# A change to a kernel

A Trainium2 kernel in Tile for eight cores. Each change is traced through the code before it is run; then its result is given, and at the end why.

## The inputs

From the reference program:

~~~python
D_MODEL = 1024
BATCH = 1
SEQ = 512
DEPTH = 2
CHUNK = 64
MIX_WIDTH = D_MODEL
SSM_WIDTH = MIX_WIDTH // 2
SSM_GROUP_CH = 16
SSM_GROUPS = SSM_WIDTH // SSM_GROUP_CH
SSM_STATE = 64
DT_MIN = 1e-3
DT_MAX = 1e-1
ATTN_WIDTH = MIX_WIDTH - SSM_WIDTH
HEAD_DIM = 64
N_HEADS = ATTN_WIDTH // HEAD_DIM
Q_BLOCK = 128
IN_WIDTH = SSM_WIDTH + 3 * ATTN_WIDTH + N_HEADS
PEER_HEADS = 8
PEER_N_KEYS = 128
PEER_EXPERTS = PEER_N_KEYS * PEER_N_KEYS
PEER_TOPK = 16
PEER_QUERY_DIM = 128
PEER_HALF = PEER_QUERY_DIM // 2
PEER_BLOCK = 128
RMS_EPS = 1e-6
kernel_name = "hybrid_s5_fox_peer_trunk"
~~~

The reference program's inputs, by name, type and shape, before any split over the cores:

~~~text
x: bfloat16 [1, 512, 1024]
norm1_g: bfloat16 [2, 1024]
w_in: bfloat16 [2, 1024, 2056]
ssm_lambda_re: bfloat16 [2, 32, 64]
ssm_lambda_im: bfloat16 [2, 32, 64]
ssm_log_dt: bfloat16 [2, 32]
ssm_b_re: bfloat16 [2, 32, 64, 16]
ssm_b_im: bfloat16 [2, 32, 64, 16]
ssm_c_re: bfloat16 [2, 32, 16, 64]
ssm_c_im: bfloat16 [2, 32, 16, 64]
ssm_d: bfloat16 [2, 32, 16]
ssm_w_glu: bfloat16 [2, 512, 512]
ssm_b_glu: bfloat16 [2, 512]
fox_b_f: bfloat16 [2, 8]
g_ssm_out: bfloat16 [2, 512]
g_attn_out: bfloat16 [2, 512]
w_o: bfloat16 [2, 1024, 1024]
norm2_g: bfloat16 [2, 1024]
peer_w_q: bfloat16 [2, 1024, 1024]
peer_keys: bfloat16 [2, 8, 2, 128, 64]
peer_u: bfloat16 [2, 16384, 1024]
peer_v: bfloat16 [2, 16384, 1024]
norm_f: bfloat16 [1024]
~~~

## The kernel

This version passes the check below. Parts that the changes do not touch are left out, as marked.

~~~python
import math
import concourse.bass as bass
from concourse import mybir
F32 = mybir.dt.float32
BF = mybir.dt.bfloat16
U32 = mybir.dt.uint32
ALU = mybir.AluOpType
ACTF = mybir.ActivationFunctionType
AX = mybir.AxisListType
RG = [list(range(8))]
EPS = 1e-6
NEG = -1e30
MAGIC = 12582912.0
TWO_PI_LO = 6.2831850
def input_shard_spec():
    m = ("core_a", "core_b", "hbm")
    return {
        "x": (None, m, None),
        "ssm_lambda_re": (None, m, None),
        "ssm_lambda_im": (None, m, None),
        "ssm_log_dt": (None, m),
        "ssm_b_re": (None, m, None, None),
# ... lines 23 to 30 left out
def kernel(tc, ins, outs):
    nc = tc.nc
    V, S, G, T = nc.vector, nc.scalar, nc.gpsimd, nc.tensor
    out = outs[0]
    from contextlib import ExitStack
    with ExitStack() as es:
        const = es.enter_context(tc.sbuf_pool(name="const", bufs=1))
        wts = es.enter_context(tc.sbuf_pool(name="wts", bufs=1))
        ssm = es.enter_context(tc.sbuf_pool(name="ssm", bufs=1))
        big = es.enter_context(tc.sbuf_pool(name="big", bufs=1))
        pmm = es.enter_context(tc.psum_pool(name="pmm", bufs=4))
        ptr = es.enter_context(tc.psum_pool(name="ptr", bufs=2))
        pac = es.enter_context(tc.psum_pool(name="pac", bufs=1))
        def mm_t(name="mm"):
            return pmm.tile([128, 512], F32, tag="mm", name=name)
        def tr_t(dtype, name="tr"):
            return ptr.tile([128, 512 if dtype == F32 else 1024], dtype, tag="tr", name=name)
        def ac_t(name="ac"):
            return pac.tile([128, 1024], F32, tag="ac", name=name)
        def gather(dst, src, pat, kind="rearrange"):
            pairs = list(zip(dst, src, pat))
            with tc.collective(replica_groups=RG, shared_outs=[d[:] for d in dst], sems=1) as cc:
                (sem,) = cc.sems
                tot = 0
                for d, s_, p_ in pairs:
                    tot += cc.remote_dma_broadcast_einops(d[:], s_[:], remote_sem=sem, **{kind: p_})
                cc.wait_inc(sem, tot, acquire=[d[:] for d in dst])
        pid = nc.sync.partition_id()
        identf = const.tile([128, 128], F32, name="identf")
        G.memset(identf[:], 1.0)
        G.affine_select(identf[:], identf[:], pattern=[[-1, 128]], compare_op=ALU.is_equal, fill=0.0, base=0, channel_multiplier=1)
        identb = const.tile([128, 128], BF, name="identb")
        V.tensor_copy(identb[:], identf[:])
        iota_n = const.tile([128, 128], BF, name="iota_n")
        G.iota(iota_n[:], pattern=[[1, 128]], base=0, channel_multiplier=0, allow_small_or_imprecise_dtypes=True)
        cmask = const.tile([128, 128], F32, name="cmask")
        G.memset(cmask[:], 0.0)
        G.affine_select(cmask[:], cmask[:], pattern=[[-1, 128]], compare_op=ALU.is_ge, fill=NEG, base=0, channel_multiplier=1)
        neghalf = const.tile([128, 1], F32, name="neghalf")
        G.memset(neghalf[:], -0.5)
        ones_c = const.tile([128, 1], F32, name="ones_c")
        G.memset(ones_c[:], 1.0)
        ones_b = const.tile([1, 128], BF, name="ones_b")
        G.memset(ones_b[:], 1.0)
        sg = const.tile([128, 1], F32, name="sg")
        G.memset(sg[0:64, :], 1.0)
        G.memset(sg[64:128, :], -1.0)
        selb = const.tile([128, 4, 64], BF, name="selb")
        G.memset(selb[:], 0.0)
        sel1 = const.tile([128, 16], F32, name="sel1")
# ... lines 81 to 83 left out
        wpl = const.tile([128, 4, 240], BF, name="wpl")
# ... lines 85 to 87 left out
        h = big.tile([64, 1024], F32, name="h0", tag="h", bufs=2)
        xb = const.tile([64, 1024], BF, name="xb")
        nc.sync.dma_start(out=xb[:], in_=ins["x"][0, :, :])
        V.tensor_copy(h[:], xb[:])
        grow = const.tile([48, 128], BF, name="grow")
# ... lines 93 to 99 left out
        gains = const.tile([128, 48], F32, name="gains")
        V.tensor_copy(gains[:], gp[:, 0:48])
        fb = const.tile([128, 2], BF, name="fb")
        nc.sync.dma_start(out=fb[64:65, :], in_=ins["fox_b_f"][:].rearrange("l o -> o l"))
        fbf = const.tile([128, 2], F32, name="fbf")
        V.tensor_copy(fbf[64:65, :], fb[64:65, :])
        COS = ssm.tile([128, 8, 64], F32, name="COS")
        SIN = ssm.tile([128, 8, 64], F32, name="SIN")
        SSIN = ssm.tile([128, 8, 64], F32, name="SSIN")
        DEC = ssm.tile([128, 8, 64], F32, name="DEC")
        MT = ssm.tile([128, 8, 128], F32, name="MT")
        Q1 = ssm.tile([128, 8, 8, 16], F32, name="Q1")
        Q2 = ssm.tile([128, 8, 8, 16], F32, name="Q2")
        WT = ssm.tile([128, 8, 128], F32, name="WT")
        WT2 = ssm.tile([128, 8, 128], F32, name="WT2")
        with tc.sbuf_pool(name="pre", bufs=1) as pre:
            lam = pre.tile([8, 2, 128], BF, name="lam")
# ... lines 117 to 119 left out
            dd = pre.tile([8, 16], BF, name="dd")
            nc.sync.dma_start(out=dd[:], in_=ins["ssm_d"][:].rearrange("l g h -> (l g) h"))
            dd8 = pre.tile([8, 8, 16], BF, name="dd8")
            V.tensor_copy(dd8[:], dd[:].unsqueeze(1).to_broadcast([8, 8, 16]))
            ldt = pre.tile([128, 8], BF, name="ldt")
            nc.sync.dma_start(out=ldt[:], in_=ins["ssm_log_dt"][:].rearrange("l g -> (l g)").unsqueeze(0).to_broadcast([128, 8]))
            X1b = pre.tile([128, 8, 16], BF, name="X1b")
            X2b = pre.tile([128, 8, 16], BF, name="X2b")
# ... lines 128 to 130 left out
            CN = pre.tile([64, 2, 2, 2, 64], BF, name="CN")
# ... lines 132 to 140 left out
            lrli = pre.tile([128, 24], F32, name="lrli")
            V.tensor_copy(lrli[:], pp[:, 0:24])
            lr, li, dcol = lrli[:, 0:8], lrli[:, 8:16], lrli[:, 16:24]
            CT1 = pre.tile([128, 8, 16], F32, name="CT1")
            CT2 = pre.tile([128, 8, 16], F32, name="CT2")
# ... lines 146 to 152 left out
            X1 = pre.tile([128, 8, 16], F32, name="X1")
            X2 = pre.tile([128, 8, 16], F32, name="X2")
            V.tensor_copy(X1[:], X1b[:])
            V.tensor_copy(X2[:], X2b[:])
            dt = pre.tile([128, 8], F32, name="dt")
            S.activation(dt[:], ldt[:], ACTF.Exp)
            lrd = pre.tile([128, 8], F32, name="lrd")
            V.tensor_tensor(lrd[:], lr, dt[:], op=ALU.mult)
            tu = pre.tile([128, 8], F32, name="tu")
            V.tensor_tensor(tu[:], li, dt[:], op=ALU.mult)
            V.tensor_scalar(tu[:], tu[:], 1.0 / (2 * math.pi), None, op0=ALU.mult)
            def frac(dst, src, shape):
                t = pre.tile(shape, F32, tag="fr%d" % len(shape), name="fr")
                V.tensor_scalar(t[:], src, MAGIC, MAGIC, op0=ALU.add, op1=ALU.subtract)
                V.tensor_tensor(dst, src, t[:], op=ALU.subtract)
            frac(tu[:], tu[:], [128, 8])
            ix = pre.tile([128, 81], F32, name="ix")
# ... lines 170 to 173 left out
            t8 = pre.tile([128, 8], F32, name="t8")
            V.tensor_scalar(t8[:], tu[:], 8.0, None, op0=ALU.mult)
            frac(t8[:], t8[:], [128, 8])
            ang = pre.tile([128, 2, 8, 81], F32, name="ang")
            def outer(dst, vec, lo, hi):
                n = hi - lo
                V.tensor_tensor(dst, vec.unsqueeze(2).to_broadcast([128, 8, n]), ix[:, lo:hi].unsqueeze(1).to_broadcast([128, 8, n]), op=ALU.mult)
# ... lines 181 to 186 left out
            mag = pre.tile([128, 8, 17], F32, name="mag")
# ... lines 188 to 194 left out
            Pi = pre.tile([128, 8, 17], F32, name="Pi")
            Pr = pre.tile([128, 8, 17], F32, name="Pr")
            V.tensor_tensor(Pi[:], mag[:], ang[:, 0, :, 0:17], op=ALU.mult)
            V.tensor_tensor(Pr[:], mag[:], ang[:, 1, :, 0:17], op=ALU.mult)
            sPi = pre.tile([128, 8, 17], F32, name="sPi")
            V.tensor_scalar(sPi[:], Pi[:], sg[:, 0:1], None, op0=ALU.mult)
            sc = pre.tile([128, 8, 8], F32, name="sc")
# ... lines 202 to 218 left out
            Bb1 = pre.tile([128, 8, 16], F32, name="Bb1")
            Bb2 = pre.tile([128, 8, 16], F32, name="Bb2")
            tb = pre.tile([128, 8, 16], F32, name="tb")
# ... lines 222 to 227 left out
            Vp = pre.tile([128, 8, 15, 16], F32, name="Vp")
            G.memset(Vp[:], 0.0)
            tq = pre.tile([128, 8, 8, 16], F32, name="tq")
            SH = [128, 8, 8, 16]
            def pw(t, lo):
                return t[:, :, lo : lo + 8].unsqueeze(3).to_broadcast(SH)
            def hb(t):
                return t[:].unsqueeze(2).to_broadcast(SH)
            V.tensor_tensor(Vp[:, :, 0:8, :], pw(Pr, 9), hb(Bb1), op=ALU.mult)
# ... lines 237 to 245 left out
            for l in range(2):
# ... lines 247 to 259 left out
                S.copy(w2[:, :, 0, :], pv[:, :, 1, :])
                S.copy(w2[:, :, 1, :], pv[:, :, 0, :])
        work = es.enter_context(tc.sbuf_pool(name="work", bufs=1, reuse_waits="tile"))
        two = es.enter_context(tc.sbuf_pool(name="two", bufs=2, reuse_waits="tile"))
        oh = es.enter_context(tc.sbuf_pool(name="oh", bufs=4, reuse_waits="tile"))
        uv_ = es.enter_context(tc.sbuf_pool(name="uv", bufs=16, reuse_waits="tile"))
        def rstd_of(ssq, n, scale, name):
            t = two.tile([64, 1], F32, tag="rs", bufs=6, name=name)
            V.tensor_scalar(t[:], ssq, scale, EPS, op0=ALU.mult, op1=ALU.add)
            r = two.tile([64, 1], F32, tag="rs", bufs=6, name=name + "r")
            G.tensor_tensor(r[:], t[:], neghalf[0:64, :], op=ALU.pow)
            return r
        def sumsq(src, n):
            junk = work.tile([64, 1024], BF, tag="junk", name="junk")
            a = two.tile([64, 1], F32, tag="ssq", bufs=4, name="ssq")
            S.activation(junk[:, 0:n], src, ACTF.Square, accum_out=a[:])
            return a
        def trans8(src, gcol, hl):
            p = tr_t(F32)
            for k in range(8):
                T.transpose(p[:, 64 * k : 64 * k + 64], src[:, 128 * k : 128 * k + 128], identf[0:64, 0:64])
            t = work.tile([128, 8, 64], F32, tag="trt", name="trt")
            V.tensor_tensor(t[:], p[:].rearrange("p (k t) -> p k t", k=8), gains[:, gcol : gcol + 8].unsqueeze(2).to_broadcast([128, 8, 64]), op=ALU.mult)
            S.copy(hl[:, 0], t[:])
            V.tensor_tensor(hl[:, 1], t[:], hl[:, 0], op=ALU.subtract)
        for l in range(2):
            wi = wts.tile([128, 8, 4, 64], BF, tag="wi", name="wi")
            for b_, off in enumerate((1024, 512, 0, 1536)):
                nc.sync.dma_start(out=wi[:, :, b_, :], in_=ins["w_in"][l, :, bass.ds(pid * 64 + off, 64)].rearrange("(k p) c -> p k c", p=128))
            wf = wts.tile([128, 8, 1], BF, tag="wf", name="wf")
            nc.sync.dma_start(out=wf[:], in_=ins["w_in"][l, :, bass.ds(pid + 2048, 1)].rearrange("(k p) c -> p k c", p=128))
            wkf = wts.tile([128, 8, 65], BF, tag="wkf", name="wkf")
            V.tensor_copy(wkf[:, :, 0:64], wi[:, :, 0, :])
            V.tensor_copy(wkf[:, :, 64:65], wf[:])
            wglu = wts.tile([128, 4, 512], BF, tag="wglu", name="wglu")
            nc.sync.dma_start(out=wglu[:], in_=ins["ssm_w_glu"][l].rearrange("(k p) c -> p k c", p=128))
            bglu = wts.tile([1, 512], BF, tag="bglu", name="bglu")
            nc.sync.dma_start(out=bglu[:], in_=ins["ssm_b_glu"][l].unsqueeze(0))
            wo = big.tile([128, 8, 1024], BF, tag="wo", name="wo")
            nc.sync.dma_start(out=wo[:], in_=ins["w_o"][l].rearrange("(k p) c -> p k c", p=128))
            kn = wts.tile([128, 8, 2, 64], BF, tag="kn", name="kn")
            nc.sync.dma_start(out=kn[:], in_=ins["peer_keys"][l].rearrange("h a n d -> n h a d"))
            kbd = wts.tile([128, 8, 2, 128], BF, tag="kbd", name="kbd")
            G.memset(kbd[:], 0.0)
            pk = tr_t(BF)
            for hh in range(8):
                T.transpose(pk[:, 128 * hh : 128 * hh + 128], kn[:, hh].rearrange("n a d -> n (a d)"), identb[:])
            pkv = pk[:].rearrange("p (h n) -> p h n", h=8)
            V.tensor_copy(kbd[0:64, :, 0, :], pkv[0:64])
            V.tensor_copy(kbd[64:128, :, 1, :], pkv[64:128])
            UT, VT = [], []
            for e in range(16):
                ur = two.tile([128, 1024], BF, tag="ur", name="ur")
                nc.sync.dma_start(out=ur[:], in_=ins["peer_u"][l, 128 * e : 128 * e + 128, :])
                pu = tr_t(BF)
                for k in range(8):
                    T.transpose(pu[:, 128 * k : 128 * k + 128], ur[:, 128 * k : 128 * k + 128], identb[:])
                ut = uv_.tile([128, 8, 128], BF, tag="uv", name="ut")
                nc.any.tensor_copy(ut[:].rearrange("p k c -> p (k c)"), pu[:])
                UT.append(ut)
            r = rstd_of(sumsq(h[:], 1024)[:], 1024, 1.0 / 1024, "r1")
            xn = work.tile([64, 1024], F32, tag="xn", name="xn")
            V.tensor_scalar(xn[:], h[:], r[:, 0:1], None, op0=ALU.mult)
            xhl = two.tile([128, 2, 8, 64], BF, tag="hl", bufs=2, name="xhl")
            trans8(xn, 8 * l, xhl)
            xall = big.tile([128, 8, 2, 8, 64], BF, tag="xall", name="xall")
            gather([xall], [xhl], ["R p a k t -> S p R a k t"], "repeat")
            def xm(a, k):
                return xall[:, :, a, k, :]
            pkf = mm_t("pkf")
            pqu = mm_t("pqu")
            for k in range(8):
                for a in range(2):
                    st, sp_ = (k == 0 and a == 0), (k == 7 and a == 1)
                    T.matmul(pqu[:], lhsT=wi[:, k, 1:3, :].rearrange("p b c -> p (b c)"), rhs=xm(a, k), start=st, stop=sp_)
            for k in range(8):
                for a in range(2):
                    st, sp_ = (k == 0 and a == 0), (k == 7 and a == 1)
                    T.matmul(pkf[0:65, :], lhsT=wkf[:, k, :], rhs=xm(a, k), start=st, stop=sp_)
            pvt = mm_t("pvt")
            for k in range(8):
                for a in range(2):
                    st, sp_ = (k == 0 and a == 0), (k == 7 and a == 1)
                    T.matmul(pvt[0:64, :], lhsT=wi[:, k, 3, :], rhs=xm(a, k), start=st, stop=sp_)
            vtf = work.tile([64, 512], F32, tag="c2_", name="vtf")
# ... lines 345 to 348 left out
            wq = big.tile([128, 8, 1024], BF, tag="xall", name="wq")
            nc.sync.dma_start(out=wq[:], in_=ins["peer_w_q"][l].rearrange("(k p) c -> p k c", p=128))
            qaug = work.tile([65, 512], F32, tag="a2", name="qaug")
            kaug = work.tile([65, 512], F32, tag="b2", name="kaug")
            S.copy(qaug[0:64, :], pqu[0:64, :])
            G.memset(qaug[64:65, :], 1.0)
            S.copy(kaug[0:64, :], pkf[0:64, :])
            fw = work.tile([128, 2, 512], F32, tag="fw", name="fw")
            f0, f1 = [fw[64:65, q_, :] for q_ in range(2)]
            V.tensor_scalar(f0, pkf[64:65, :], fbf[64:65, l : l + 1], None, op0=ALU.add)
            S.activation(f1, f0, ACTF.Abs)
            S.activation(f1, f1, ACTF.Exp, scale=-1.0)
# ... lines 361 to 363 left out
            V.tensor_tensor_scan(f1, ones_c[64:65, 0:1].to_broadcast([1, 512]), f0, 0.0, op0=ALU.mult, op1=ALU.add)
            V.tensor_scalar(kaug[64:65, :], f1, -8.0, None, op0=ALU.mult)
            vaug = work.tile([128, 4, 129], BF, tag="vaug", name="vaug")
            pvv = pv[:, 0:256].rearrange("p (j c) -> p j c", j=4)
# ... lines 368 to 370 left out
            PT = work.tile([128, 4, 512], BF, tag="PT", name="PT")
            for j in range(4):
# ... lines 373 to 376 left out
                mx = two.tile([128, 1], F32, tag="mx", name="mx")
                V.tensor_reduce(mx[:], ps[:, 0:n], axis=AX.X, op=ALU.max)
                nb = two.tile([128, 1], F32, tag="nb", name="nb")
                V.tensor_scalar(nb[:], mx[:], -0.125, None, op0=ALU.mult)
                P = two.tile([128, 512], BF, tag="P", name="P")
# ... lines 382 to 394 left out
            rz = two.tile([64, 8, 1], F32, tag="rz", name="rz")
            V.reciprocal(rz[:], pov[:, :, 64:65])
            att = work.tile([64, 8, 64], F32, tag="b2", name="att")
            V.tensor_tensor(att[:], pov[:, :, 0:64], rz[:].to_broadcast([64, 8, 64]), op=ALU.mult)
            uhl = work.tile([128, 512], BF, tag="uhl", name="uhl")
            utf = work.tile([64, 512], F32, tag="d2", name="utf")
            S.copy(utf[:], pqu[64:128, :])
            V.tensor_copy(uhl[0:64, :], utf[:])
            ulo = work.tile([64, 512], BF, tag="ulo", name="ulo")
            V.tensor_tensor(ulo[:], utf[:], uhl[0:64, :], op=ALU.subtract)
            V.tensor_copy(uhl[64:128, :], ulo[:])
            pu_ = mm_t("puc")
            uv = uhl[:].rearrange("p (c s) -> p s c", s=8)
# ... lines 408 to 410 left out
            Uc = work.tile([128, 4, 64], F32, tag="Uc", name="Uc")
            S.copy(Uc[:].rearrange("p g c -> p (g c)"), pu_[:, 0:256])
# ... lines 413 to 420 left out
            Z = work.tile([128, 256], F32, tag="Z", name="Z")
            Z2 = work.tile([128, 256], F32, tag="Z2", name="Z2")
            V.tensor_tensor(Z[:], px[:, 0:256], cl, op=ALU.mult)
            V.tensor_tensor(Z2[:], px[:, 256:512], ssl, op=ALU.mult)
            V.tensor_tensor(Z[:], Z[:], Z2[:], op=ALU.add)
            V.tensor_tensor_scan(Z2[:], DEC[:, 4 * l : 4 * l + 4, :].rearrange("p g c -> p (g c)"), Z[:], 0.0, op0=ALU.mult, op1=ALU.add)
            ZC = work.tile([128, 4, 65], F32, tag="ZC", name="ZC")
            ZS = work.tile([128, 4, 65], F32, tag="ZS", name="ZS")
            G.memset(ZC[:, :, 0:1], 0.0)
            G.memset(ZS[:, :, 0:1], 0.0)
            z2v = Z2[:].rearrange("p (g c) -> p g c", g=4)
# ... lines 432 to 440 left out
            ysb = work.tile([64, 8, 64], F32, tag="d2", name="ysb")
            S.activation(ysb[:].rearrange("p s (g h) -> p g s h", g=4), py[0:64, :].rearrange("p (g s h) -> p g s h", g=4, s=8), ACTF.Gelu_apprx_tanh)
            ain = work.tile([64, 8, 64], F32, tag="ain", name="ain")
            sin_ = work.tile([64, 8, 64], F32, tag="sin", name="sin")
# ... lines 445 to 450 left out
            ghl = work.tile([128, 2, 256], BF, tag="ghl", name="ghl")
# ... lines 452 to 458 left out
            th = work.tile([64, 512], F32, tag="a2", name="th")
            S.activation(th[:], pz[0:64, :], ACTF.Tanh, scale=0.5)
            mixed = work.tile([64, 1024], F32, tag="xn", name="mixed")
            ys = work.tile([64, 512], F32, tag="c2_", name="ys")
# ... lines 463 to 467 left out
            mhl = two.tile([128, 2, 8, 64], BF, tag="hl", bufs=2, name="mhl")
            trans8(mixed, 32 + 8 * l, mhl)
            pw2 = ac_t("pwo")
            for hf in range(2):
                for k in range(8):
                    for a in range(2):
                        T.matmul(pw2[0:64, 512 * hf : 512 * hf + 512], lhsT=mhl[:, a, k, :], rhs=wo[:, k, 512 * hf : 512 * hf + 512], start=(k == 0 and a == 0), stop=(k == 7 and a == 1))
            h1 = big.tile([64, 1024], F32, tag="h", bufs=2, name="h1")
            V.tensor_tensor(h1[:], h[:], pw2[0:64, :], op=ALU.add)
            r2 = rstd_of(sumsq(h1[:], 1024)[:], 1024, 1.0 / 1024, "r2")
            hn = work.tile([64, 1024], F32, tag="xn", name="hn")
            V.tensor_scalar(hn[:], h1[:], r2[:, 0:1], None, op0=ALU.mult)
            hhl = two.tile([128, 2, 8, 64], BF, tag="hl", bufs=2, name="hhl")
            trans8(hn, 16 + 8 * l, hhl)
            hh_ = two.tile([128, 8, 64], BF, tag="hh", bufs=1, name="hh")
            V.tensor_copy(hh_[:], hhl[:, 0])
            hall = big.tile([128, 8, 8, 64], BF, tag="hall", name="hall")
            gather([hall], [hh_], ["R p k t -> S p R k t"], "repeat")
            qhl = work.tile([128, 2, 8, 64], BF, tag="c2_", name="qhl")
            pq = mm_t("pq")
            for hh in range(8):
                for k in range(8):
                    for a in range(2):
                        T.matmul(pq[:, 64 * hh : 64 * hh + 64], lhsT=wq[:, k, 128 * hh : 128 * hh + 128], rhs=hhl[:, a, k, :], start=(k == 0 and a == 0), stop=(k == 7 and a == 1))
# ... lines 492 to 498 left out
            sc_ = work.tile([128, 8, 128], F32, tag="PT", name="sc")
            S.copy(sc_[:].rearrange("p r n -> p (r n)"), psc[:])
            top = work.tile([128, 8, 16], F32, tag="top", name="top")
            tix = work.tile([128, 8, 16], U32, tag="tix", name="tix")
            for q_ in range(8):
                s2 = two.tile([128, 128], F32, tag="s2", name="s2")
# ... lines 505 to 509 left out
            tixf = work.tile([128, 8, 16], BF, tag="tixf", name="tixf")
            V.tensor_copy(tixf[:], tix[:])
            cand = work.tile([128, 4, 16, 16], F32, tag="fw", name="cand")
            tv = top[:].rearrange("p (h a) i -> p h a i", a=2)
            V.tensor_tensor(cand[:], tv[:, :, 0, :].unsqueeze(3).to_broadcast([128, 4, 16, 16]), tv[:, :, 1, :].unsqueeze(2).to_broadcast([128, 4, 16, 16]), op=ALU.add)
            best = work.tile([128, 4, 16], F32, tag="best", name="best")
            pos = work.tile([128, 4, 16], U32, tag="pos", name="pos")
            for q_ in range(4):
                cq = cand[:, q_].rearrange("p i j -> p (i j)")
                c2 = two.tile([128, 256], F32, tag="c2", name="c2")
# ... lines 520 to 524 left out
            D = work.tile([128, 3, 4, 16], BF, tag="D", name="D")
            ex = work.tile([128, 4, 16], F32, tag="ex", name="ex")
            V.tensor_tensor(ex[:], best[:], best[:, :, 0:1].to_broadcast([128, 4, 16]), op=ALU.subtract)
            S.activation(ex[:], ex[:], ACTF.Exp)
            es_ = work.tile([128, 4, 1], F32, tag="es", name="es")
# ... lines 530 to 532 left out
            pij = work.tile([128, 2, 4, 16], U32, tag="pij", name="pij")
            V.tensor_scalar(pij[:, 0], pos[:], 4, None, op0=ALU.logical_shift_right)
            V.tensor_scalar(pij[:, 1], pos[:], 15, None, op0=ALU.bitwise_and)
            pijf = work.tile([128, 2, 4, 16], BF, tag="pijf", name="pijf")
            V.tensor_copy(pijf[:], pij[:])
            txv = tixf[:].rearrange("p (h a) i -> p h a i", a=2)
            eq = work.tile([128, 4, 16, 16], BF, tag="d2", name="eq")
# ... lines 540 to 546 left out
            pd = tr_t(BF)
            for q_ in range(3):
                for hg in range(2):
                    T.transpose(pd[64 * hg : 64 * hg + 64, 64 * q_ : 64 * q_ + 64], D[64 * hg : 64 * hg + 64, q_].rearrange("p a b -> p (a b)"), identb[64 * hg : 64 * hg + 64, 64 * hg : 64 * hg + 64])
            DT = work.tile([128, 3, 64], F32, tag="DT", name="DT")
            V.tensor_copy(DT[:].rearrange("p a b -> p (a b)"), pd[:, 0:192])
            act = big.tile([128, 16, 512], BF, tag="xall", name="act")
            for e in range(16):
# ... lines 555 to 558 left out
            for e in range(16):
                vt = uv_.tile([128, 1024], BF, tag="uv", name="vt")
                nc.sync.dma_start(out=vt[:], in_=ins["peer_v"][l, 128 * e : 128 * e + 128, :])
                VT.append(vt)
            pr_ = []
            gbuf = big.tile([128, 4, 8, 16, 16], BF, tag="wo", name="gbuf")
            for j in range(4):
                gs = gbuf[:, j % 2]
                for b4 in range(4):
                    pgt = mm_t("pgt")
                    for t4 in range(4):
                        t_ = 16 * j + 4 * b4 + t4
                        A = oh.tile([128, 128], BF, tag="A", name="A")
                        B = oh.tile([128, 128], BF, tag="B", name="B")
                        V.tensor_scalar(A[:], iota_n[:], DT[:, 0, t_ : t_ + 1], None, op0=ALU.is_equal)
# ... lines 574 to 576 left out
                    nc.any.tensor_copy(dst, pgt[:].rearrange("p (t n) -> p t n", t=4))
                gr = gbuf[:, 2 + j % 2]
                gather([gr], [gs], ["R p S n i -> S p R n i"])
                cf = two.tile([128, 16, 8, 16], BF, tag="cf", bufs=1, name="cf")
# ... lines 581 to 583 left out
                po1 = mm_t("po1")
                po2 = mm_t("po2")
                for e in range(16):
                    for hf, pp_ in ((0, po1), (1, po2)):
                        T.matmul(pp_[:], lhsT=cf[:, e].rearrange("p R i -> p (R i)"), rhs=VT[e][:, 512 * hf : 512 * hf + 512], start=(e == 0), stop=(e == 15))
                part = two.tile([128, 1024], BF, tag="part", name="part")
                S.copy(part[:, 0:512], po1[:])
                V.tensor_copy(part[:, 512:1024], po2[:])
                pr = two.tile([128, 1024], BF, tag="pr", bufs=4, name="pr")
                gather([pr], [part], ["R (S i) d -> S (R i) d"])
                pr_.append(pr)
            psum_ = ac_t("psum")
            for hf in range(2):
                for j in range(4):
                    T.matmul(psum_[0:64, 512 * hf : 512 * hf + 512], lhsT=selb[:, j, :], rhs=pr_[j][:, 512 * hf : 512 * hf + 512], start=(j == 0), stop=(j == 3))
            h2 = big.tile([64, 1024], F32, tag="h", bufs=2, name="h2")
# ... lines 600 to 602 left out
        nfb = work.tile([64, 1024], BF, tag="a2", name="nfb")
        nc.sync.dma_start(out=nfb[:], in_=ins["norm_f"][:].unsqueeze(0).to_broadcast([64, 1024]))
        fo = work.tile([64, 1024], BF, tag="c2_", name="fo")
        V.scalar_tensor_tensor(fo[:], h[:], r[:, 0:1], nfb[:], op0=ALU.mult, op1=ALU.mult)
        fall = big.tile([64, 8, 1024], BF, tag="xall", name="fall")
# ... lines 608 to 610 left out
~~~

## The check

Each version is built for the chip and then run in the instruction-level simulator with its race detector on. The run must end, and the outputs must be finite and agree with the reference within bounds. A version can fail by a data race, a semaphore race, a deadlock, NaN or inf, wrong values, a read of memory that it has not written, or a refusal by the build. The simulator fills memory that was never written with NaN and refuses most reads of bytes that still belong to an earlier tile. Tile gives a tile its slot at its first write; tiles of one tag take their slots in the order in which the code first writes them, while other ready work may be reordered; a deadlock over slots is found when the kernel is built.

## Change 1, to the kernel above

~~~diff
--- before.py
+++ after.py
@@ -39,12 +39,14 @@
         ssm = es.enter_context(tc.sbuf_pool(name="ssm", bufs=1))
         big = es.enter_context(tc.sbuf_pool(name="big", bufs=1))
         pmm = es.enter_context(tc.psum_pool(name="pmm", bufs=4))
-        ptr = es.enter_context(tc.psum_pool(name="ptr", bufs=2))
+        ptr = es.enter_context(tc.psum_pool(name="ptr", bufs=1))
         pac = es.enter_context(tc.psum_pool(name="pac", bufs=1))
         def mm_t(name="mm"):
             return pmm.tile([128, 512], F32, tag="mm", name=name)
         def tr_t(dtype, name="tr"):
             return ptr.tile([128, 512 if dtype == F32 else 1024], dtype, tag="tr", name=name)
+        def ut_t():
+            return ptr.tile([128, 1024], BF, tag="utr", name="utr")
         def ac_t(name="ac"):
             return pac.tile([128, 1024], F32, tag="ac", name=name)
         def gather(dst, src, pat, kind="rearrange"):
@@ -112,7 +114,10 @@
         Q2 = ssm.tile([128, 8, 8, 16], F32, name="Q2")
         WT = ssm.tile([128, 8, 128], F32, name="WT")
         WT2 = ssm.tile([128, 8, 128], F32, name="WT2")
-        with tc.sbuf_pool(name="pre", bufs=1) as pre:
+        work = es.enter_context(tc.sbuf_pool(name="work", bufs=1, reuse_waits="tile"))
+        two = es.enter_context(tc.sbuf_pool(name="two", bufs=2, reuse_waits="tile"))
+        uv_ = es.enter_context(tc.sbuf_pool(name="uv", bufs=16, reuse_waits="tile"))
+        def ssm_prep(pre):
             lam = pre.tile([8, 2, 128], BF, name="lam")
             for c_, nm in enumerate(("ssm_lambda_re", "ssm_lambda_im")):
                 for hf in range(2):
@@ -227,7 +232,7 @@
             V.tensor_tensor(Bb2[:], Bb2[:], tb[:], op=ALU.add)
             Vp = pre.tile([128, 8, 15, 16], F32, name="Vp")
             G.memset(Vp[:], 0.0)
-            tq = pre.tile([128, 8, 8, 16], F32, name="tq")
+            tq = work.tile([128, 8, 8, 16], F32, tag="PT", name="tq")
             SH = [128, 8, 8, 16]
             def pw(t, lo):
                 return t[:, :, lo : lo + 8].unsqueeze(3).to_broadcast(SH)
@@ -243,7 +248,7 @@
             V.tensor_tensor(tq[:], pw(Pi, 1), hb(CT1), op=ALU.mult)
             V.tensor_tensor(Q2[:], Q2[:], tq[:], op=ALU.add)
             V.tensor_scalar(Q2[:], Q2[:], -1.0, None, op0=ALU.mult)
-            for l in range(2):
+            def mt_build(l):
                 pm = mm_t("pmT")
                 pw_ = mm_t("pwT")
                 for g in range(4):
@@ -259,10 +264,7 @@
                 w2 = WT2[:, 4 * l : 4 * l + 4, :].rearrange("p g (a q) -> p g a q", a=2)
                 S.copy(w2[:, :, 0, :], pv[:, :, 1, :])
                 S.copy(w2[:, :, 1, :], pv[:, :, 0, :])
-        work = es.enter_context(tc.sbuf_pool(name="work", bufs=1, reuse_waits="tile"))
-        two = es.enter_context(tc.sbuf_pool(name="two", bufs=2, reuse_waits="tile"))
-        oh = es.enter_context(tc.sbuf_pool(name="oh", bufs=4, reuse_waits="tile"))
-        uv_ = es.enter_context(tc.sbuf_pool(name="uv", bufs=16, reuse_waits="tile"))
+            return mt_build
         def rstd_of(ssq, n, scale, name):
             t = two.tile([64, 1], F32, tag="rs", bufs=6, name=name)
             V.tensor_scalar(t[:], ssq, scale, EPS, op0=ALU.mult, op1=ALU.add)
@@ -274,14 +276,19 @@
             a = two.tile([64, 1], F32, tag="ssq", bufs=4, name="ssq")
             S.activation(junk[:, 0:n], src, ACTF.Square, accum_out=a[:])
             return a
-        def trans8(src, gcol, hl):
+        def trans8(src, gcol, hi, lo):
             p = tr_t(F32)
             for k in range(8):
                 T.transpose(p[:, 64 * k : 64 * k + 64], src[:, 128 * k : 128 * k + 128], identf[0:64, 0:64])
+            pv3 = p[:].rearrange("p (k t) -> p k t", k=8)
+            gb = gains[:, gcol : gcol + 8].unsqueeze(2).to_broadcast([128, 8, 64])
+            if lo is None:
+                V.tensor_tensor(hi, pv3, gb, op=ALU.mult)
+                return
             t = work.tile([128, 8, 64], F32, tag="trt", name="trt")
-            V.tensor_tensor(t[:], p[:].rearrange("p (k t) -> p k t", k=8), gains[:, gcol : gcol + 8].unsqueeze(2).to_broadcast([128, 8, 64]), op=ALU.mult)
-            S.copy(hl[:, 0], t[:])
-            V.tensor_tensor(hl[:, 1], t[:], hl[:, 0], op=ALU.subtract)
+            V.tensor_tensor(t[:], pv3, gb, op=ALU.mult)
+            S.copy(hi, t[:])
+            V.tensor_tensor(lo, t[:], hi, op=ALU.subtract)
         for l in range(2):
             wi = wts.tile([128, 8, 4, 64], BF, tag="wi", name="wi")
             for b_, off in enumerate((1024, 512, 0, 1536)):
@@ -291,6 +298,20 @@
             wkf = wts.tile([128, 8, 65], BF, tag="wkf", name="wkf")
             V.tensor_copy(wkf[:, :, 0:64], wi[:, :, 0, :])
             V.tensor_copy(wkf[:, :, 64:65], wf[:])
+            A_ = 2 if l == 0 else 1
+            r = rstd_of(sumsq(h[:], 1024)[:], 1024, 1.0 / 1024, "r1")
+            xn = work.tile([64, 1024], F32, tag="xn", name="xn")
+            V.tensor_scalar(xn[:], h[:], r[:, 0:1], None, op0=ALU.mult)
+            xhl = two.tile([128, 8, A_, 64], BF, tag="hl", name="xhl")
+            trans8(xn, 8 * l, xhl[:, :, 0, :], xhl[:, :, 1, :] if l == 0 else None)
+            xall = big.tile([128, 8, 8, A_, 64], BF, tag="xall", name="xall")
+            gather([xall], [xhl], ["R p k a t -> S p R k a t"], "repeat")
+            if l == 0:
+                with tc.sbuf_pool(name="pre", bufs=1) as pre:
+                    mtb = ssm_prep(pre)
+                    mtb(0)
+                    mtb(1)
+                late = es.enter_context(tc.sbuf_pool(name="late", bufs=2, reuse_waits="tile"))
             wglu = wts.tile([128, 4, 512], BF, tag="wglu", name="wglu")
             nc.sync.dma_start(out=wglu[:], in_=ins["ssm_w_glu"][l].rearrange("(k p) c -> p k c", p=128))
             bglu = wts.tile([1, 512], BF, tag="bglu", name="bglu")
@@ -299,63 +320,32 @@
             nc.sync.dma_start(out=wo[:], in_=ins["w_o"][l].rearrange("(k p) c -> p k c", p=128))
             kn = wts.tile([128, 8, 2, 64], BF, tag="kn", name="kn")
             nc.sync.dma_start(out=kn[:], in_=ins["peer_keys"][l].rearrange("h a n d -> n h a d"))
-            kbd = wts.tile([128, 8, 2, 128], BF, tag="kbd", name="kbd")
-            G.memset(kbd[:], 0.0)
-            pk = tr_t(BF)
-            for hh in range(8):
-                T.transpose(pk[:, 128 * hh : 128 * hh + 128], kn[:, hh].rearrange("n a d -> n (a d)"), identb[:])
-            pkv = pk[:].rearrange("p (h n) -> p h n", h=8)
-            V.tensor_copy(kbd[0:64, :, 0, :], pkv[0:64])
-            V.tensor_copy(kbd[64:128, :, 1, :], pkv[64:128])
-            UT, VT = [], []
-            for e in range(16):
-                ur = two.tile([128, 1024], BF, tag="ur", name="ur")
-                nc.sync.dma_start(out=ur[:], in_=ins["peer_u"][l, 128 * e : 128 * e + 128, :])
-                pu = tr_t(BF)
-                for k in range(8):
-                    T.transpose(pu[:, 128 * k : 128 * k + 128], ur[:, 128 * k : 128 * k + 128], identb[:])
-                ut = uv_.tile([128, 8, 128], BF, tag="uv", name="ut")
-                nc.any.tensor_copy(ut[:].rearrange("p k c -> p (k c)"), pu[:])
-                UT.append(ut)
-            r = rstd_of(sumsq(h[:], 1024)[:], 1024, 1.0 / 1024, "r1")
-            xn = work.tile([64, 1024], F32, tag="xn", name="xn")
-            V.tensor_scalar(xn[:], h[:], r[:, 0:1], None, op0=ALU.mult)
-            xhl = two.tile([128, 2, 8, 64], BF, tag="hl", bufs=2, name="xhl")
-            trans8(xn, 8 * l, xhl)
-            xall = big.tile([128, 8, 2, 8, 64], BF, tag="xall", name="xall")
-            gather([xall], [xhl], ["R p a k t -> S p R a k t"], "repeat")
             def xm(a, k):
-                return xall[:, :, a, k, :]
+                return xall[:, :, k, a, :]
             pkf = mm_t("pkf")
             pqu = mm_t("pqu")
-            for k in range(8):
-                for a in range(2):
-                    st, sp_ = (k == 0 and a == 0), (k == 7 and a == 1)
-                    T.matmul(pqu[:], lhsT=wi[:, k, 1:3, :].rearrange("p b c -> p (b c)"), rhs=xm(a, k), start=st, stop=sp_)
-            for k in range(8):
-                for a in range(2):
-                    st, sp_ = (k == 0 and a == 0), (k == 7 and a == 1)
-                    T.matmul(pkf[0:65, :], lhsT=wkf[:, k, :], rhs=xm(a, k), start=st, stop=sp_)
             pvt = mm_t("pvt")
-            for k in range(8):
-                for a in range(2):
-                    st, sp_ = (k == 0 and a == 0), (k == 7 and a == 1)
-                    T.matmul(pvt[0:64, :], lhsT=wi[:, k, 3, :], rhs=xm(a, k), start=st, stop=sp_)
+            for dst, w_ in (
+                (pkf[0:65, :], lambda k: wkf[:, k, :]),
+                (pqu[:], lambda k: wi[:, k, 1:3, :].rearrange("p b c -> p (b c)")),
+                (pvt[0:64, :], lambda k: wi[:, k, 3, :]),
+            ):
+                for k in range(8):
+                    for a in range(A_):
+                        T.matmul(dst, lhsT=w_(k), rhs=xm(a, k), start=(k == 0 and a == 0), stop=(k == 7 and a == A_ - 1))
             vtf = work.tile([64, 512], F32, tag="c2_", name="vtf")
             S.copy(vtf[:], pvt[0:64, :])
             pv = tr_t(F32)
             for j in range(4):
                 T.transpose(pv[:, 64 * j : 64 * j + 64], vtf[:, 128 * j : 128 * j + 128], identf[0:64, 0:64])
             wq = big.tile([128, 8, 1024], BF, tag="xall", name="wq")
-            nc.sync.dma_start(out=wq[:], in_=ins["peer_w_q"][l].rearrange("(k p) c -> p k c", p=128))
+            nc.gpsimd.dma_start(out=wq[:], in_=ins["peer_w_q"][l].rearrange("(k p) c -> p k c", p=128))
             qaug = work.tile([65, 512], F32, tag="a2", name="qaug")
             kaug = work.tile([65, 512], F32, tag="b2", name="kaug")
-            S.copy(qaug[0:64, :], pqu[0:64, :])
-            G.memset(qaug[64:65, :], 1.0)
-            S.copy(kaug[0:64, :], pkf[0:64, :])
             fw = work.tile([128, 2, 512], F32, tag="fw", name="fw")
             f0, f1 = [fw[64:65, q_, :] for q_ in range(2)]
             V.tensor_scalar(f0, pkf[64:65, :], fbf[64:65, l : l + 1], None, op0=ALU.add)
+            S.preload_act_table_set("natural_log_exp_and_others")
             S.activation(f1, f0, ACTF.Abs)
             S.activation(f1, f1, ACTF.Exp, scale=-1.0)
             S.activation(f1, f1, ACTF.Ln, bias=1.0)
@@ -363,7 +353,11 @@
             V.tensor_tensor(f0, f0, f1, op=ALU.subtract)
             V.tensor_tensor_scan(f1, ones_c[64:65, 0:1].to_broadcast([1, 512]), f0, 0.0, op0=ALU.mult, op1=ALU.add)
             V.tensor_scalar(kaug[64:65, :], f1, -8.0, None, op0=ALU.mult)
-            vaug = work.tile([128, 4, 129], BF, tag="vaug", name="vaug")
+            S.copy(kaug[0:64, :], pkf[0:64, :])
+            S.copy(qaug[0:64, :], pqu[0:64, :])
+            G.memset(qaug[64:65, :], 1.0)
+            mix = big.tile([128, 2048], F32, tag="hall", name="mix")
+            vaug = mix[:, 0:260].bitcast(BF)[:, 0:516].rearrange("p (j c) -> p j c", j=4)
             pvv = pv[:, 0:256].rearrange("p (j c) -> p j c", j=4)
             V.tensor_copy(vaug[:, :, 0:64], pvv)
             G.memset(vaug[:, :, 64:65], 1.0)
@@ -396,20 +390,20 @@
             V.reciprocal(rz[:], pov[:, :, 64:65])
             att = work.tile([64, 8, 64], F32, tag="b2", name="att")
             V.tensor_tensor(att[:], pov[:, :, 0:64], rz[:].to_broadcast([64, 8, 64]), op=ALU.mult)
-            uhl = work.tile([128, 512], BF, tag="uhl", name="uhl")
+            uhl = mix[:, 260:516].bitcast(BF)
             utf = work.tile([64, 512], F32, tag="d2", name="utf")
             S.copy(utf[:], pqu[64:128, :])
             V.tensor_copy(uhl[0:64, :], utf[:])
-            ulo = work.tile([64, 512], BF, tag="ulo", name="ulo")
-            V.tensor_tensor(ulo[:], utf[:], uhl[0:64, :], op=ALU.subtract)
-            V.tensor_copy(uhl[64:128, :], ulo[:])
+            ulo = mix[0:64, 516:772].bitcast(BF)
+            V.tensor_tensor(ulo, utf[:], uhl[0:64, :], op=ALU.subtract)
+            V.tensor_copy(uhl[64:128, :], ulo)
             pu_ = mm_t("puc")
-            uv = uhl[:].rearrange("p (c s) -> p s c", s=8)
+            uv = uhl.rearrange("p (c s) -> p s c", s=8)
             for g in range(4):
                 for s in range(8):
                     T.matmul(pu_[:, 64 * g : 64 * g + 64], lhsT=wpl[:, g, 112 - 16 * s : 240 - 16 * s], rhs=uv[:, s, :], start=(s == 0), stop=(s == 7))
-            Uc = work.tile([128, 4, 64], F32, tag="Uc", name="Uc")
-            S.copy(Uc[:].rearrange("p g c -> p (g c)"), pu_[:, 0:256])
+            Uc = mix[:, 772:1028].rearrange("p (g c) -> p g c", g=4)
+            S.copy(Uc.rearrange("p g c -> p (g c)"), pu_[:, 0:256])
             px = mm_t("px")
             for g in range(4):
                 n = 4 * l + g
@@ -418,17 +412,16 @@
             cl = COS[:, 4 * l : 4 * l + 4, :].rearrange("p g c -> p (g c)")
             sl = SIN[:, 4 * l : 4 * l + 4, :].rearrange("p g c -> p (g c)")
             ssl = SSIN[:, 4 * l : 4 * l + 4, :].rearrange("p g c -> p (g c)")
-            Z = work.tile([128, 256], F32, tag="Z", name="Z")
-            Z2 = work.tile([128, 256], F32, tag="Z2", name="Z2")
-            V.tensor_tensor(Z[:], px[:, 0:256], cl, op=ALU.mult)
-            V.tensor_tensor(Z2[:], px[:, 256:512], ssl, op=ALU.mult)
-            V.tensor_tensor(Z[:], Z[:], Z2[:], op=ALU.add)
-            V.tensor_tensor_scan(Z2[:], DEC[:, 4 * l : 4 * l + 4, :].rearrange("p g c -> p (g c)"), Z[:], 0.0, op0=ALU.mult, op1=ALU.add)
+            Z, Z2 = mix[:, 1028:1284], mix[:, 1284:1540]
+            V.tensor_tensor(Z, px[:, 0:256], cl, op=ALU.mult)
+            V.tensor_tensor(Z2, px[:, 256:512], ssl, op=ALU.mult)
+            V.tensor_tensor(Z, Z, Z2, op=ALU.add)
+            V.tensor_tensor_scan(Z2, DEC[:, 4 * l : 4 * l + 4, :].rearrange("p g c -> p (g c)"), Z, 0.0, op0=ALU.mult, op1=ALU.add)
             ZC = work.tile([128, 4, 65], F32, tag="ZC", name="ZC")
-            ZS = work.tile([128, 4, 65], F32, tag="ZS", name="ZS")
+            ZS = mix[:, 1540:1800].rearrange("p (g c) -> p g c", g=4)
             G.memset(ZC[:, :, 0:1], 0.0)
             G.memset(ZS[:, :, 0:1], 0.0)
-            z2v = Z2[:].rearrange("p (g c) -> p g c", g=4)
+            z2v = Z2.rearrange("p (g c) -> p g c", g=4)
             V.tensor_tensor(ZC[:, :, 1:65], z2v, COS[:, 4 * l : 4 * l + 4, :], op=ALU.mult)
             V.tensor_tensor(ZS[:, :, 1:65], z2v, SIN[:, 4 * l : 4 * l + 4, :], op=ALU.mult)
             py = mm_t("py")
@@ -440,6 +433,24 @@
                 T.matmul(o_, lhsT=ZS[:, g, 0:64], rhs=Q2[:, n].rearrange("p s h -> p (s h)"), start=False, stop=True)
             ysb = work.tile([64, 8, 64], F32, tag="d2", name="ysb")
             S.activation(ysb[:].rearrange("p s (g h) -> p g s h", g=4), py[0:64, :].rearrange("p (g s h) -> p g s h", g=4, s=8), ACTF.Gelu_apprx_tanh)
+            kbd = wts.tile([128, 8, 2, 128], BF, tag="kbd", name="kbd")
+            G.memset(kbd[:], 0.0)
+            pk = ut_t()
+            for hh in range(8):
+                T.transpose(pk[:, 128 * hh : 128 * hh + 128], kn[:, hh].rearrange("n a d -> n (a d)"), identb[:])
+            pkv = pk[:].rearrange("p (h n) -> p h n", h=8)
+            V.tensor_copy(kbd[0:64, :, 0, :], pkv[0:64])
+            V.tensor_copy(kbd[64:128, :, 1, :], pkv[64:128])
+            UT, VT = [], []
+            for e in range(16):
+                ur = two.tile([128, 1024], BF, tag="ur", name="ur")
+                nc.sync.dma_start(out=ur[:], in_=ins["peer_u"][l, 128 * e : 128 * e + 128, :])
+                pu = ut_t()
+                for k in range(8):
+                    T.transpose(pu[:, 128 * k : 128 * k + 128], ur[:, 128 * k : 128 * k + 128], identb[:])
+                ut = uv_.tile([128, 8, 128], BF, tag="uv", name="ut")
+                nc.any.tensor_copy(ut[:].rearrange("p k c -> p (k c)"), pu[:])
+                UT.append(ut)
             ain = work.tile([64, 8, 64], F32, tag="ain", name="ain")
             sin_ = work.tile([64, 8, 64], F32, tag="sin", name="sin")
             gather([sin_, ain], [ysb, att], ["R (S q) s f -> S (q s) R f", "R t S f -> S t R f"])
@@ -465,22 +476,25 @@
             rs = rstd_of(sumsq(ys[:], 512)[:], 512, 0.25 / 512, "rsm")
             V.tensor_scalar(mixed[:, 0:512], ys[:], rs[:, 0:1], 0.5, op0=ALU.mult, op1=ALU.mult)
             V.tensor_scalar(mixed[:, 512:1024], av, ra[:, 0:1], None, op0=ALU.mult)
-            mhl = two.tile([128, 2, 8, 64], BF, tag="hl", bufs=2, name="mhl")
-            trans8(mixed, 32 + 8 * l, mhl)
+            mhl = two.tile([128, 8, 2, 64], BF, tag="hl", name="mhl")
+            trans8(mixed, 32 + 8 * l, mhl[:, :, 0, :], mhl[:, :, 1, :])
             pw2 = ac_t("pwo")
+            h1 = big.tile([64, 1024], F32, tag="h", bufs=2, name="h1")
+            sq2 = []
             for hf in range(2):
+                c_ = slice(512 * hf, 512 * hf + 512)
                 for k in range(8):
-                    for a in range(2):
-                        T.matmul(pw2[0:64, 512 * hf : 512 * hf + 512], lhsT=mhl[:, a, k, :], rhs=wo[:, k, 512 * hf : 512 * hf + 512], start=(k == 0 and a == 0), stop=(k == 7 and a == 1))
-            h1 = big.tile([64, 1024], F32, tag="h", bufs=2, name="h1")
-            V.tensor_tensor(h1[:], h[:], pw2[0:64, :], op=ALU.add)
-            r2 = rstd_of(sumsq(h1[:], 1024)[:], 1024, 1.0 / 1024, "r2")
+                    T.matmul(pw2[:, c_], lhsT=mhl[:, k].rearrange("p a t -> p (a t)"), rhs=wo[:, k, c_], start=(k == 0), stop=(k == 7))
+                V.tensor_tensor(h1[:, c_], h[:, c_], pw2[0:64, c_], op=ALU.add)
+                V.tensor_tensor(h1[:, c_], h1[:, c_], pw2[64:128, c_], op=ALU.add)
+                sq2.append(sumsq(h1[:, c_], 512))
+            V.tensor_tensor(sq2[0][:], sq2[0][:], sq2[1][:], op=ALU.add)
+            r2 = rstd_of(sq2[0][:], 1024, 1.0 / 1024, "r2")
             hn = work.tile([64, 1024], F32, tag="xn", name="hn")
             V.tensor_scalar(hn[:], h1[:], r2[:, 0:1], None, op0=ALU.mult)
-            hhl = two.tile([128, 2, 8, 64], BF, tag="hl", bufs=2, name="hhl")
-            trans8(hn, 16 + 8 * l, hhl)
             hh_ = two.tile([128, 8, 64], BF, tag="hh", bufs=1, name="hh")
-            V.tensor_copy(hh_[:], hhl[:, 0])
+            hlo = two.tile([128, 8, 64], BF, tag="hlo", bufs=1, name="hlo")
+            trans8(hn, 16 + 8 * l, hh_[:], hlo[:])
             hall = big.tile([128, 8, 8, 64], BF, tag="hall", name="hall")
             gather([hall], [hh_], ["R p k t -> S p R k t"], "repeat")
             qhl = work.tile([128, 2, 8, 64], BF, tag="c2_", name="qhl")
@@ -488,7 +502,7 @@
             for hh in range(8):
                 for k in range(8):
                     for a in range(2):
-                        T.matmul(pq[:, 64 * hh : 64 * hh + 64], lhsT=wq[:, k, 128 * hh : 128 * hh + 128], rhs=hhl[:, a, k, :], start=(k == 0 and a == 0), stop=(k == 7 and a == 1))
+                        T.matmul(pq[:, 64 * hh : 64 * hh + 64], lhsT=wq[:, k, 128 * hh : 128 * hh + 128], rhs=(hh_, hlo)[a][:, k, :], start=(k == 0 and a == 0), stop=(k == 7 and a == 1))
             S.copy(qhl[:, 0].rearrange("p h t -> p (h t)"), pq[:])
             V.tensor_tensor(qhl[:, 1].rearrange("p h t -> p (h t)"), pq[:], qhl[:, 0].rearrange("p h t -> p (h t)"), op=ALU.subtract)
             psc = ac_t("psc")
@@ -544,58 +558,86 @@
                 V.tensor_tensor(eq[:], eq[:], txv[:, :, a, :].unsqueeze(2).to_broadcast(SH4), op=ALU.mult)
                 with nc.allow_low_precision("one-hot sums of small integers are exact"):
                     V.tensor_reduce(D[:, a], eq[:], axis=AX.X, op=ALU.add)
-            pd = tr_t(BF)
-            for q_ in range(3):
-                for hg in range(2):
-                    T.transpose(pd[64 * hg : 64 * hg + 64, 64 * q_ : 64 * q_ + 64], D[64 * hg : 64 * hg + 64, q_].rearrange("p a b -> p (a b)"), identb[64 * hg : 64 * hg + 64, 64 * hg : 64 * hg + 64])
+            act = big.tile([128, 16, 512], BF, tag="xall", name="act")
+            gbuf = big.tile([128, 4, 8, 16, 16], BF, tag="wo", name="gbuf")
+            for e in range(16):
+                vt = uv_.tile([128, 1024], BF, tag="uv", name="vt")
+                nc.sync.dma_start(out=vt[:], in_=ins["peer_v"][l, 128 * e : 128 * e + 128, :])
+                VT.append(vt)
             DT = work.tile([128, 3, 64], F32, tag="DT", name="DT")
-            V.tensor_copy(DT[:].rearrange("p a b -> p (a b)"), pd[:, 0:192])
-            act = big.tile([128, 16, 512], BF, tag="xall", name="act")
-            for e in range(16):
+            pr_, cfs = {}, {}
+            def u_stage(e):
                 pa = mm_t("pa")
                 for k in range(8):
                     T.matmul(pa[:], lhsT=UT[e][:, k, :], rhs=hall[:, :, k, :], start=(k == 0), stop=(k == 7))
                 S.activation(act[:, e, :], pa[:], ACTF.Gelu_apprx_tanh)
-            for e in range(16):
-                vt = uv_.tile([128, 1024], BF, tag="uv", name="vt")
-                nc.sync.dma_start(out=vt[:], in_=ins["peer_v"][l, 128 * e : 128 * e + 128, :])
-                VT.append(vt)
-            pr_ = []
-            gbuf = big.tile([128, 4, 8, 16, 16], BF, tag="wo", name="gbuf")
-            for j in range(4):
-                gs = gbuf[:, j % 2]
+            def d_stage():
+                pd = tr_t(BF)
+                for q_ in range(3):
+                    for hg in range(2):
+                        T.transpose(pd[64 * hg : 64 * hg + 64, 64 * q_ : 64 * q_ + 64], D[64 * hg : 64 * hg + 64, q_].rearrange("p a b -> p (a b)"), identb[64 * hg : 64 * hg + 64, 64 * hg : 64 * hg + 64])
+                V.tensor_copy(DT[:].rearrange("p a b -> p (a b)"), pd[:, 0:192])
+            def g_stage(j):
+                gs, gr = gbuf[:, j % 2], gbuf[:, 2 + j % 2]
                 for b4 in range(4):
                     pgt = mm_t("pgt")
                     for t4 in range(4):
                         t_ = 16 * j + 4 * b4 + t4
-                        A = oh.tile([128, 128], BF, tag="A", name="A")
-                        B = oh.tile([128, 128], BF, tag="B", name="B")
-                        V.tensor_scalar(A[:], iota_n[:], DT[:, 0, t_ : t_ + 1], None, op0=ALU.is_equal)
+                        A = late.tile([128, 128], BF, tag="A", bufs=16, name="A")
+                        B = late.tile([128, 128], BF, tag="B", bufs=16, name="B")
+                        G.tensor_scalar(A[:], iota_n[:], DT[:, 0, t_ : t_ + 1], None, op0=ALU.is_equal)
                         V.tensor_scalar(B[:], iota_n[:], DT[:, 1, t_ : t_ + 1], DT[:, 2, t_ : t_ + 1], op0=ALU.is_equal, op1=ALU.mult)
                         T.matmul(pgt[:, 128 * t4 : 128 * t4 + 128], lhsT=B[:], rhs=A[:], start=True, stop=True)
                     dst = gs.rearrange("p S n i -> p i (S n)")[:, 4 * b4 : 4 * b4 + 4, :]
-                    nc.any.tensor_copy(dst, pgt[:].rearrange("p (t n) -> p t n", t=4))
+                    S.copy(dst, pgt[:].rearrange("p (t n) -> p t n", t=4))
+                gather([gr], [gs], ["R p S n i -> S p R n i"])
+            def c_stage(j):
                 gr = gbuf[:, 2 + j % 2]
-                gather([gr], [gs], ["R p S n i -> S p R n i"])
-                cf = two.tile([128, 16, 8, 16], BF, tag="cf", bufs=1, name="cf")
+                cf = late.tile([128, 16, 8, 16], BF, tag="cf", bufs=2, name="cf")
                 av_ = act[:].rearrange("p n (R j i) -> p R n j i", R=8, j=4)
                 for R_ in range(8):
                     V.tensor_tensor(cf[:, :, R_, :], av_[:, R_, :, j, :], gr[:, R_], op=ALU.mult)
+                cfs[j] = cf
+            def v_stage(j):
                 po1 = mm_t("po1")
                 po2 = mm_t("po2")
                 for e in range(16):
                     for hf, pp_ in ((0, po1), (1, po2)):
-                        T.matmul(pp_[:], lhsT=cf[:, e].rearrange("p R i -> p (R i)"), rhs=VT[e][:, 512 * hf : 512 * hf + 512], start=(e == 0), stop=(e == 15))
-                part = two.tile([128, 1024], BF, tag="part", name="part")
+                        T.matmul(pp_[:], lhsT=cfs[j][:, e].rearrange("p R i -> p (R i)"), rhs=VT[e][:, 512 * hf : 512 * hf + 512], start=(e == 0), stop=(e == 15))
+                part = late.tile([128, 1024], BF, tag="part", name="part")
                 S.copy(part[:, 0:512], po1[:])
                 V.tensor_copy(part[:, 512:1024], po2[:])
-                pr = two.tile([128, 1024], BF, tag="pr", bufs=4, name="pr")
+                pr = late.tile([128, 1024], BF, tag="pr", bufs=3, name="pr")
                 gather([pr], [part], ["R (S i) d -> S (R i) d"])
-                pr_.append(pr)
+                pr_[j] = pr
             psum_ = ac_t("psum")
-            for hf in range(2):
-                for j in range(4):
+            def r_stage(j):
+                for hf in range(2):
                     T.matmul(psum_[0:64, 512 * hf : 512 * hf + 512], lhsT=selb[:, j, :], rhs=pr_[j][:, 512 * hf : 512 * hf + 512], start=(j == 0), stop=(j == 3))
+            with tc.manual_schedule(engines={mybir.EngineType.PE}):
+                for e in range(12):
+                    u_stage(e)
+                d_stage()
+                u_stage(12)
+                u_stage(13)
+                g_stage(0)
+                u_stage(14)
+                g_stage(1)
+                u_stage(15)
+                c_stage(0)
+                v_stage(0)
+                c_stage(1)
+                g_stage(2)
+                v_stage(1)
+                c_stage(2)
+                r_stage(0)
+                g_stage(3)
+                v_stage(2)
+                c_stage(3)
+                r_stage(1)
+                v_stage(3)
+                r_stage(2)
+                r_stage(3)
             h2 = big.tile([64, 1024], F32, tag="h", bufs=2, name="h2")
             V.tensor_tensor(h2[:], h1[:], psum_[0:64, :], op=ALU.add)
             h = h2
~~~

### Trace

1. Hunks in order.
 - `ptr` goes to `bufs=1` and gains a second tag, "utr", through `ut_t`.
 - `work`, `two` and `uv_` open earlier; the pre block becomes `ssm_prep(pre)`, `tq` moves to tag "PT", the l loop becomes `mt_build`, and pool `oh` goes.
 - `trans8` takes `hi, lo`.
 - Norm, `xhl` and the `xall` gather move up with layout (k, a) and `A_` = 2 or 1; prep runs inside l==0; `late` opens.
 - `kbd` and the UT loads move down; projections are reordered; `wq` loads on the GpSimd queue; a table preload is added.
 - `mix` (tag "hall") holds vaug, uhl, ulo, Uc, Z, Z2, ZS.
 - `pw2` uses 128 rows; `h1` is done by halves; `hlo` is new.
 - Expert phase becomes stages under `manual_schedule`; `A` moves to GpSimd; `cf` has 2 buffers and `pr` has 3.

2. PSUM space. `pmm` has 4 banks, `ptr` two one-bank tags, `pac` one 4096-byte tile. 4 + 2 + 2 = 8 banks, exactly the eight in the Trainium skill's PSUM page.

3. Does one "tr" slot jam? `pv` is read by `vaug` copies before the attention loop; p is drained in `trans8`; `pd` is drained by the DT copy. `pk` and each `pu` use "utr", drained before the next. Some "tr" users lie in left-out lines; none printed holds one tile while writing another.

4. SBUF, in bytes per partition, 32-byte padding.
 - const 6944; ssm 8192 + 20480 = 28672; wts 16448; big 8192 + 16384 + 16384 + 8192 = 49152; uv 32768.
 - work: junk 2048, trt 2048, xn 4096, c2_ 2048, a2 2048, b2 2048, fw 4096, PT 4096, d2 2048, ZC 1056, ain 2048, sin 2048, ghl 1024, small ones 4000: 34752.
 - two: rs 192, ssq 128, hl 4096, ur 4096, mx/nb/rz 192, P 2048, hh 1024, hlo 1024, s2 1024, c2 2048: 15872.
 - Sum 184608. late: A 4096, B 4096, cf 8192, part 4096, pr 6144 = 26624, giving 211232.
 - pre without tq: Vp 7680, ang 5184, a frac temporary up to 5184, four of 544, the rest about 6816: 27040, giving 211648.
 The limit is about 208 KiB, about 212,800. Both fit by over 1 KiB; tiles in left-out lines cannot be counted. The old kernel's printed total comes to about 209248, so those tiles had at most about 3,600. Moving `tq` to "PT" (8·8·16·4 = 4096, equal to PT's 4·512·2) saves what is needed. Tight, but the printed lines show no overflow.

5. Scope of names. `ssm_prep` uses closures over `ins`, `sg`, the ssm tiles; `mt_build(l)` takes its own `l`. `mtb(0)` and `mtb(1)` run before `pre` closes, and `late` enters after it, so nesting is last in, first out. MT, Q1, WT are written before their first use in the SSM part. Closed.

6. `xall` layout. `xhl` is [128, 8, A_, 64]; the pattern "R p k a t -> S p R k a t" matches `xall` [128, 8, 8, A_, 64]; `xm` indexes `xall[:, :, k, a, :]`, [128, 8, 64], 512 columns. With `A_`=1, `stop` falls at a=0, k=7. In layer 1 the input is rounded to bf16 and the low part dropped: relative error about 2^-9 on the last layer's projections. Could that flip top-k choices? Only near ties, and the residual stream stays in fp32. A tolerance question that the printed lines do not settle; the residual damps it.

7. `mix` ranges in words: vaug 0–260 (520 bf16, 516 used = 4·129), uhl 260–516 (512 bf16), ulo 516–772 on 64 rows, Uc 772–1028, Z 1028–1284, Z2 1284–1540, ZS 1540–1800 (4·65). Disjoint, below 2048; 8192 bytes equals hall's 8·8·64·2. uhl's two halves and ulo are written before the matmul. ZS column 0 comes from the memset. Does a peer's `hall` gather overwrite `mix` still in use? `hall` is a later tile of the same one-buffer tag, listed in `shared_outs`, so its slot follows the last ZS read, as `act`/`xall` reuse relies on already. Closed by tag release.

8. `pw2`. lhsT [128, 128] = (a, t): rows 0–63 the high part, 64–127 the low part. The two adds each take one PSUM input and one SBUF input; the Trainium skill's Vector page ties its hang to two SBUF inputs in different quadrants, which this is not. Half 1 writes the other bank while half 0 is read, so no bank is shared. The two `sumsq` results add up before `rstd_of`; `ssq` has 4 slots.

9. `hh_`, `hlo`: `trans8` writes both; the query matmuls pick `(hh_, hlo)[a][:, k, :]`, same values as the old `hhl`.

10. uv slots. vt[0]'s DMA stands in code before `u_stage(0)` reads UT[0], yet needs UT[0]'s slot. Is that a cycle? `u_stage(0)` needs UT[0], hall and a "mm" bank, nothing from VT; other ready work may pass the waiting DMA. vt[15] follows `u_stage(15)`, which the PE order places before `v_stage(0)`, the first reader. No cycle.

11. PE order against slots. Code order and manual order are the same, so "mm" first writes agree: u0..u11, u12, u13, four `pgt`, u14, and so on.
 - `c_stage(0)` reads gr slot 2 before `g_stage(2)` gathers into it; gs slot 0 is rewritten after gather 0 read it.
 - cf 2 needs cf 0, freed by `v_stage(0)`.
 - pr 3 needs pr 0, freed by `r_stage(0)`, before `v_stage(3)`.
 - A and B: 16 slots, one stage each; stage 1 takes slots freed by stage 0's matmuls.
 No stage waits for a later one, and all eight cores run the same sequence.

12. `psum_` accumulates across `r_stage` 0..3 with other matmuls between. Those use `pmm` or `ptr` banks; start is at j=0 once per half, each half in its own bank, so no `first_mm` clears another group. psc has been copied out before. DT is written in `d_stage`, before `g_stage(0)`.

13. GpSimd operands. `A` reads iota_n and DT, both SBUF; `pgt` is copied by ScalarE. The wq DMA on GpSimd is plain, and its slot follows the `xall` reads. The G memset of `vaug` is SBUF. Legal.

14. Riskiest new access: layer-spanning reuse of `mix`/`hall` and three `pr` slots, closed by `r_stage(0)` preceding `v_stage(3)` and by tag release. Remaining doubts are the narrow SBUF total and the bf16-only layer 1 input. Neither turns into a failure on the printed lines; a pass is forecast.

Verdict before the run: it passes the check (chance of passing: 73 in 100).

### Result

The version passed the check.

## Why change 1 passed

A near version read memory that it had not written, or went out of bounds:

~~~text
concourse.bass_interp.WorkerFailure: Worker process crashed during simulation: 2 (exit code 1), 7 (exit code 1)
Worker 2 raised RuntimeError: Attempt to read data for sbuf tensor act_1305 (id: 190) accessed memory that's potentially conflicting with
- wq_519 (line 341, id: 80)
(The other workers' errors are in this exception's `raised`, and on stderr.)
~~~

From that version to this one:

~~~diff
--- before.py
+++ after.py
@@ -592,5 +592,7 @@
                     S.copy(dst, pgt[:].rearrange("p (t n) -> p t n", t=4))
                 gather([gr], [gs], ["R p S n i -> S p R n i"])
-                cf = late.tile([128, 16, 8, 16], BF, tag="cf", bufs=1, name="cf")
+            def c_stage(j):
+                gr = gbuf[:, 2 + j % 2]
+                cf = late.tile([128, 16, 8, 16], BF, tag="cf", bufs=2, name="cf")
                 av_ = act[:].rearrange("p n (R j i) -> p R n j i", R=8, j=4)
                 for R_ in range(8):
@@ -606,5 +608,5 @@
                 S.copy(part[:, 0:512], po1[:])
                 V.tensor_copy(part[:, 512:1024], po2[:])
-                pr = late.tile([128, 1024], BF, tag="pr", bufs=4, name="pr")
+                pr = late.tile([128, 1024], BF, tag="pr", bufs=3, name="pr")
                 gather([pr], [part], ["R (S i) d -> S (R i) d"])
                 pr_[j] = pr
@@ -623,10 +625,14 @@
                 g_stage(1)
                 u_stage(15)
+                c_stage(0)
                 v_stage(0)
+                c_stage(1)
                 g_stage(2)
                 v_stage(1)
+                c_stage(2)
                 r_stage(0)
                 g_stage(3)
                 v_stage(2)
+                c_stage(3)
                 r_stage(1)
                 v_stage(3)
~~~

The place most easily broken is the `cf` product's read of `act`. `act` takes tag "xall", the bytes `wq` held. `u_stage(e)` writes only `act[:, e, :]`, while the product reads every expert block through `av_[:, R_, :, j, :]`.

In the near version that product stood inside `g_stage(j)`, and `g_stage(0)` is called after `u_stage(13)`. Blocks 14 and 15 (bytes 14336 to 16383 per partition, where `wq[:, 7, :]` lay) had no earlier writer in the code. Tile takes dependencies from the order traced, so the multiply could wait only for blocks 0 to 13. `g_stage(1)`, after `u_stage(14)`, still lacked block 15.

The message agrees: a read of `act_1305` met bytes "potentially conflicting with" `wq_519`. It names both tiles but not the reading instruction; only the `cf` products read `act`, and only those of `g_stage(0)` and `g_stage(1)` stood before the writer of a block they read.

This version moves the product to `c_stage(j)` and calls `c_stage(0)` directly after `u_stage(15)`. All 16 blocks then have earlier writers, and every later `c_stage` follows too. The gathers still start early, inside `g_stage(0)` and `g_stage(1)`.

The deciding rule comes from the stated check: most reads of bytes still belonging to an earlier tile are refused. The code supplies the order.

The trace in hindsight. The pass was reached without the decisive check. Step 11 followed `gr`, `gs`, `cf`, `pr`, `A` and `B`, and step 10 placed `u_stage(15)` before `v_stage(0)`, but neither asked whether all 16 `act` blocks are written before `c_stage(0)` reads them. Step 14 named `mix`/`hall` and `pr` as riskiest instead.

The counts hold on recount: 184608 bytes, plus 26624 for `late`, is 211232; with `pre` it is at most 211648; the old printed total is 209248. Step 4's left-out tiles, step 3's left-out "tr" users and step 6's tolerance were open; the result settles that space sufficed and the layer 1 rounding stayed within the simulator check's bounds. It settles nothing about a chip (not run).

To carry over. When a per-block producer loop is interleaved with its consumers, check for each consumer that every block its slice spans has a writer earlier in code order, above all when the tile reuses an earlier tile's tag.
